# A change to a kernel

A Trainium2 kernel in Tile for eight cores. Each change is traced through the code before it is run; then its result is given, and at the end why.

## The inputs

From the reference program:

~~~python
D_MODEL = 1024
BATCH = 1
SEQ = 512
DEPTH = 1
HEAD_DIM = 64
N_HEADS = D_MODEL // HEAD_DIM
SB_HEADS = N_HEADS // 4
SWA_HEADS = N_HEADS // 2
SWA_KV_HEADS = SWA_HEADS // 4
MOBA_HEADS = N_HEADS - SB_HEADS - SWA_HEADS
SB_W = SB_HEADS * HEAD_DIM
SWA_W = SWA_HEADS * HEAD_DIM
SWA_KV_W = SWA_KV_HEADS * HEAD_DIM
MOBA_W = MOBA_HEADS * HEAD_DIM
MIX_W = SB_W + SWA_W + MOBA_W
IN_W = 3 * SB_W + SWA_W + 2 * SWA_KV_W + 3 * MOBA_W
Q_BLOCK = 128
WINDOW = 128
MOBA_BLOCK = 256
MOBA_TOPK = 3
NUM_BUCKETS = 32
MAX_DISTANCE = 128
BIAS_HEADS = SWA_HEADS + MOBA_HEADS
N_EXPERTS = 32
TOP_K = 4
D_FF = D_MODEL
SWIGLU_LIMIT = 7.0
SWIGLU_ALPHA = 1.702
MOE_BLOCK = 256
EPS = 1e-6
NEG = -1e30
kernel_name = "hymba_style_sb_swa_moba_moe_trunk"
_drawn_inputs = setup_float32
def setup_float32(seed: int = 0) -> dict:
    key = jax.random.key(0)
    ks = jax.random.split(key, 20)
    f32 = jnp.float32
    nrm = lambda k, shape, s: jax.random.normal(k, shape, f32) * s
    return {
        "x": nrm(ks[0], (BATCH, SEQ, D_MODEL), 1.0),
        "c": nrm(ks[1], (BATCH, D_MODEL), 1.0),
        "w_in": nrm(ks[2], (DEPTH, D_MODEL, IN_W), D_MODEL ** -0.5),
        "w_out": nrm(ks[3], (DEPTH, MIX_W, D_MODEL), MIX_W ** -0.5),
        "g_norm_mix": 1.0 + nrm(ks[4], (DEPTH, D_MODEL), 0.1),
        "g_norm_ffn": 1.0 + nrm(ks[5], (DEPTH, D_MODEL), 0.1),
        "g_group": 1.0 + nrm(ks[6], (DEPTH, MIX_W), 0.1),
        "w_mod": nrm(ks[7], (DEPTH, D_MODEL, 6 * D_MODEL), 0.5 * D_MODEL ** -0.5),
        "b_mod": nrm(ks[8], (DEPTH, 6 * D_MODEL), 0.02),
        "swa_sinks": nrm(ks[9], (DEPTH, SWA_HEADS), 1.0),
        "rel_bias": nrm(ks[10], (NUM_BUCKETS, BIAS_HEADS), 0.5),
        "w_router": nrm(ks[11], (DEPTH, D_MODEL, N_EXPERTS), D_MODEL ** -0.5),
        "b_router": nrm(ks[12], (DEPTH, N_EXPERTS), 0.01),
        "w_gate_up": nrm(ks[13], (DEPTH, N_EXPERTS, D_MODEL, 2 * D_FF), D_MODEL ** -0.5),
        "b_gate_up": nrm(ks[14], (DEPTH, N_EXPERTS, 2 * D_FF), 0.02),
        "w_down": nrm(ks[15], (DEPTH, N_EXPERTS, D_FF, D_MODEL), D_FF ** -0.5),
        "b_down": nrm(ks[16], (DEPTH, N_EXPERTS, D_MODEL), 0.02),
        "g_final": 1.0 + nrm(ks[17], (D_MODEL,), 0.1),
    }
def setup_float32(seed=0):
    import zlib
    import numpy as np
    out = dict(_drawn_inputs(seed))
    spreads = {}
    factors = {'swa_sinks': 4.415, 'b_router': 5.638, 'b_gate_up': 8.0, 'b_down': 8.0}
    for name, (base, spread) in spreads.items():
        noise = np.random.default_rng([zlib.crc32(name.encode()), seed]).standard_normal(out[name].shape)
        drawn = base * np.exp(spread * noise) if base else spread * noise
        out[name] = __import__('jax').numpy.asarray(drawn.astype(out[name].dtype))
    for name, factor in factors.items():
        out[name] = (out[name] * factor).astype(out[name].dtype)
    return out
def setup_inputs():
    return {k: jnp.asarray(v).astype(jnp.bfloat16) for k, v in setup_float32(0).items()}
~~~

## The kernel

This version passes the check below. Parts that the changes do not touch are left out, as marked.

~~~python
import math
import ml_dtypes
import numpy as np
import concourse.bass as bass
from concourse import mybir
from concourse.kernels.custom_comms.mesh import (
    tile_mesh_allgather_device,
    tile_mesh_alltoall_device,
)
BF = mybir.dt.bfloat16
F32 = mybir.dt.float32
I32 = mybir.dt.int32
AF = mybir.ActivationFunctionType
ALU = mybir.AluOpType
AX = mybir.AxisListType
C3 = ("core_a", "core_b", "hbm")
GROUPS = [list(range(8))]
NEGV = -1e30
EPS = 1e-6
P = 128
CAP = 96
JCAP = 72
N0 = 11
N1 = 6
def input_shard_spec():
    return {
        "c": (None, C3),
        "w_mod": (None, C3, None),
        "w_out": (None, None, "hbm"),
        "g_norm_ffn": (None, "hbm"),
        "g_final": ("hbm",),
        "swa_sinks": (None, C3),
    }
def _bucket(n):
    n = np.maximum(n, 0)
    nf = np.maximum(n, 1).astype(np.float32)
    large = 16 + (np.log(nf / np.float32(16)) / np.float32(math.log(8.0)) * np.float32(16)).astype(np.int32)
    return np.where(n < 16, n, np.minimum(large, 31))
def _bias_select():
    out = np.zeros((8, 33, 1152), np.float32)
    for pid in range(8):
        h = pid % 2
        for m in range(384):
            d = 255 - m
            if 0 <= d < 128:
                out[pid, _bucket(np.array(d)), m] = 1.0
            else:
                out[pid, 32, m] = NEGV
        for m in range(768):
            d = 510 + h - m
            if d >= 0:
                out[pid, _bucket(np.array(d)), 384 + m] = 1.0
            else:
                out[pid, 32, 384 + m] = NEGV
    return out
def _sb_mask():
    out = np.zeros((8, P, 768), np.float32)
    p = np.arange(P)[:, None]
    for pid in range(8):
        h = pid % 2
        i = np.arange(256)[None, :]
        for kb in range(2):
            out[pid, :, kb * 256:(kb + 1) * 256] = np.where(128 * kb + p < 2 * i + h, 0.0, NEGV)
        i = np.arange(128, 256)[None, :]
        for kb in range(2, 4):
            o = 512 + (kb - 2) * 128
            out[pid, :, o:o + 128] = np.where(128 * kb + p < 2 * i + h, 0.0, NEGV)
    return out
def _consts():
    k = np.arange(P)[:, None]
    m = np.arange(P)[None, :]
    cols = [
        (k == m),
        (k + m == P - 1),
        -(k >= m).astype(np.float32),
        (k < m),
        np.broadcast_to(m, (P, P)),
    ]
    return np.concatenate([np.asarray(c, np.float32) for c in cols], axis=1)
def kernel(tc, ins, outs):
    nc = tc.nc
    out = outs[0]
    bf = ml_dtypes.bfloat16
    pid = nc.partition_id()
    hd = pid // 2
    hh = pid % 2
    par = pid // 4
    csel = nc.inline_tensor(np.stack([np.tile(np.array([1.0 - (r % 2), r % 2, r, 0.0]), (P, 1)) for r in range(8)]).astype(np.float32), name="csel")
    cbias = nc.inline_tensor(_bias_select().astype(bf), name="cbias")
    cmask = nc.inline_tensor(_sb_mask().astype(bf), name="cmask")
    cov = nc.inline_tensor(np.concatenate([np.arange(32)[:, None], np.zeros((32, 2)), np.eye(32), np.tile(CAP + JCAP * np.arange(6), (32, 1)), np.tile(8 * np.arange(4), (32, 1))], 1).astype(np.float32), name="cov")
    cmat = nc.inline_tensor(_consts().astype(bf), name="cmat")
    scr = nc.dram_tensor("bias_scratch", [1, 1152], BF)
    def dep(a, b):
        tc.add_manual_dep(a.ins, b.ins.name, mybir.DependencyInfo(mybir.DependencyClass.Sync, mybir.DependencyReason.DATA), reason="dma throttle")
    def rsq(dst, src):
        nc.gpsimd.tensor_scalar(out=dst, in0=src, scalar1=EPS, scalar2=None, op0=ALU.add)
        nc.gpsimd.tensor_tensor(out=dst, in0=dst, in1=mhalf[:] if len(dst.shape) == 2 else mhalf[:].unsqueeze(2).to_broadcast([P, 4, 2]), op=ALU.pow)
# ... lines 99 to 102 left out
    def wload(dst, src, after=None):
# ... lines 104 to 111 left out
        for _ in range(2):
# ... lines 113 to 119 left out
    with es:
        cst = es.enter_context(tc.sbuf_pool(name="cst", bufs=1))
        w01 = es.enter_context(tc.sbuf_pool(name="w01", bufs=2))
        cm = cst.tile([P, 5 * P], BF, name="cm")
        ident, anti, ntri, stri, iota = [cm[:, i * P:(i + 1) * P] for i in range(5)]
        cones = cst.tile([P, 2 * P + 2], BF, name="cones")
# ... lines 126 to 128 left out
        wz = cst.tile([P, 512], BF, name="wz")
        nc.gpsimd.memset(wz[:], 0.0)
        def warm(dst, n, lhs=None, rhs=None, after=None):
            for _ in range(n):
                w_ = tc.keep_in_program_order(nc.tensor.matmul(dst, lhsT=wz[:, 0:P] if lhs is None else lhs, rhs=wz[:] if rhs is None else rhs, start=True, stop=True))
                if after is not None:
                    dep(w_, after)
                    after = None
        hsel = cst.tile([P, 4], F32, name="hsel")
        x2 = cst.tile([P, 512], F32, name="x2")
        gfin = cst.tile([P, 512], BF, name="gfin")
        modT = cst.tile([P, 48], F32, name="modT")
        rb = cst.tile([P, 32], F32, name="rb")
        bT = cst.tile([P, 96], F32, name="bT")
        covt = cst.tile([32, 45], F32, name="covt")
        u_all = cst.tile([P, 8, 512], BF, name="u_all")
        r_all = cst.tile([P, 8, 34], F32, name="r_all")
        halfm = cst.tile([P, 16], F32, name="halfm")
# ... lines 147 to 149 left out
        def release(n, after=None):
            for _ in range(min(n, len(pend))):
                wload(*pend.pop(0), after)
                after = None
        def load_expert(idx, pool, halves=False, lazy=False):
            put = (lambda d_, s_: pend.append((d_, s_))) if lazy else wload
            sg = ins["w_gate_up"][0, bass.ds(idx, 1)].rearrange("e (k p) f -> p (e k) f", p=P)
            sd = ins["w_down"][0, bass.ds(idx, 1)].rearrange("e (k p) f -> p (e k) f", p=P)
            gu = [[None, None], [None, None]]
            dn = [None, None]
            for hf in range(2):
                for which in range(2):
                    w = pool.tile([P, 8, 512], BF, name=f"gu{hf}{which}")
                    for k in (0, 4):
                        put(w[:, k:k + 4, :], sg[:, k:k + 4, which * 1024 + hf * 512:which * 1024 + hf * 512 + 512])
                    gu[hf][which] = w
            for hf in range(2):
                w = pool.tile([P, 8, 512], BF, name=f"dn{hf}")
                for k in (0, 4):
# ... lines 169 to 172 left out
                    put(w[:, k:k + 4, :], sd[:, k:k + 4, hf * 512:hf * 512 + 512])
                dn[hf] = w
            return gu, dn
        es4 = es.enter_context(contextlib.ExitStack())
        with tc.sbuf_pool(name="att", bufs=1) as at, tc.psum_pool(name="psA", bufs=1) as ps, contextlib.ExitStack() as es3, contextlib.ExitStack() as es2:
            def bank(tag, dt=F32):
                return ps.tile([P, 512 if dt == F32 else 1024], dt, name=tag, bufs={"z": 2, "s": 4, "t": 2}[tag])
            er = es2.enter_context(tc.sbuf_pool(name="early", bufs=1))
            ct = er.tile([P, 1], BF, name="ct")
            nc.sync.dma_start(out=ct[:], in_=ins["c"][0].rearrange("(p o) -> p o", o=1))
            wmod = er.tile([P, 6144], BF, name="wmod")
            nc.sync.dma_start(out=wmod[:, 0:2048], in_=ins["w_mod"][0][:, 0:2048])
            nc.sync.dma_start(out=cm[:, 0:P], in_=cmat[:, 0:P])
            vec = er.tile([60, P], BF, name="vec")
# ... lines 187 to 189 left out
            xt = er.tile([P, 4, 1024], BF, name="xt")
# ... lines 191 to 193 left out
            tcol = at.tile([33, 2], BF, name="tcol")
# ... lines 195 to 197 left out
            cb = er.tile([33, 1152], BF, name="cb")
            nc.sync.dma_start(out=cb[:], in_=cbias[bass.ds(pid, 1)].rearrange("a p t -> (a p) t"))
            win = er.tile([P, 8, 576], BF, name="win")
# ... lines 201 to 205 left out
            cact = at.tile([P, 1], BF, name="cact")
            nc.scalar.activation(cact[:], ct[:], AF.Silu)
            tc.keep_in_program_order(nc.scalar.preload_act_table_set("natural_log_exp_and_others"))
            vecT = at.tile([P, 60], F32, name="vecT")
            bmodT = vecT[:, 0:48]
            def mod_mine(c0, c1, tag, keep=False):
                n = c1 - c0
                pm = bank("t")
                for j in range(n):
                    m_ = nc.tensor.matmul(pm[:, j:j + 1], lhsT=wmod[:, (c0 + j) * P:(c0 + j + 1) * P], rhs=cact[:], start=True, stop=True)
                    if keep and j == 0:
                        tc.keep_in_program_order(m_)
                mine = at.tile([P, n], F32, name=f"mine{tag}")
                cp = nc.vector.tensor_copy(mine[:], pm[:, 0:n])
                allm = at.tile([P, 8, n], F32, name=f"allm{tag}")
                tile_mesh_allgather_device(tc, allm[:], mine[:], "R p f -> S p R f", replica_groups=GROUPS)
                return cp, allm
            _, alla = mod_mine(0, 16, "a")
# ... lines 224 to 229 left out
            A1 = at.tile([P, 8], F32, name="A1")
            a1i = nc.vector.scalar_tensor_tensor(out=A1[:], in0=modT[:, 8:16], scalar=1.0, in1=vecT[:, 48:56], op0=ALU.add, op1=ALU.mult)
            ssq = at.tile([P, 4], F32, name="ssq")
            xn = xt
            junk = er.tile([P, 1024], BF, name="junk")
            junk2 = er.tile([P, 1024], BF, name="junk2")
            rstd = at.tile([P, 4], F32, name="rstd")
            epsb = cst.tile([P, 1], F32, name="epsb")
            nc.vector.memset(epsb[:], EPS)
            mhalf = cst.tile([P, 4], F32, name="mhalf")
            nc.vector.memset(mhalf[:], -0.5)
            hT = er.tile([P, 8, 512], BF, name="hT")
# ... lines 242 to 262 left out
            vrow = er.tile([1, 1152], BF, name="vrow")
# ... lines 264 to 267 left out
            ggrow = er.tile([16, 64], BF, name="ggrow")
# ... lines 269 to 271 left out
            nmsb = at.tile([P, 768], BF, name="nmsb")
            nc.sync.dma_start(out=nmsb[:], in_=cmask[bass.ds(pid, 1)].rearrange("a p t -> (a p) t"))
            sinkc = at.tile([P, 1], BF, name="sinkc")
            nc.sync.dma_start(out=sinkc[:], in_=ins["swa_sinks"][0:1, 0:1].to_broadcast([P, 1]))
            tc.keep_in_program_order(nc.sync.dma_start(out=scr[:, :], in_=vrow[:]))
            bsw = at.tile([P, 256], BF, name="bsw")
            bmb = at.tile([P, 768], BF, name="bmb")
            scf = scr[:, :]
            def hankel(off, step, n):
                return bass.AP(tensor=scf.tensor, offset=off, ap=[[step, P], [1, n]])
            wo = at.tile([P, 8, 512], BF, name="wo")
# ... lines 283 to 286 left out
            xres = at.tile([P, 512], BF, name="xres")
            small.append((xres[:], ins["x"][0].rearrange("(t p) d -> t p d", p=P)[bass.ds(hd, 1), :, bass.ds(hh * 512, 512)].rearrange("a p d -> (a p) d")))
            wr = at.tile([P, 8, 32], BF, name="wr")
            small.append((wr[:], ins["w_router"][0].rearrange("(k p) e -> p k e", p=P)))
            wrh = at.tile([P, 4, 32], BF, name="wrh")
            small.append((wrh[:], ins["w_router"][0].rearrange("(a k p) e -> a p k e", p=P, k=4)[bass.ds(hh, 1)].rearrange("a p k e -> (a p) k e")))
            brb = at.tile([P, 32], BF, name="brb")
            small.append((brb[:], ins["b_router"][0:1, :].to_broadcast([P, 32])))
            small.append((gfin[:], ins["g_final"][:].unsqueeze(0).to_broadcast([P, 512])))
            bgu = at.tile([96, P], BF, name="bgu")
# ... lines 297 to 310 left out
            recv = at.tile([P, 8, P], BF, name="recv")
            qs = at.tile([P, 256], BF, name="qs")
            kk = at.tile([P, 512], BF, name="kk")
            qw = at.tile([64, 512], BF, name="qw")
            kw = at.tile([64, 512], BF, name="kw")
            v = at.tile([P, 4, 192], BF, name="v")
            def projT(c0, rhs, n):
                pp = bank("s")
                for o in range(0, n, 256):
                    for k in range(8):
                        nc.tensor.matmul(pp[:, o:o + 256], lhsT=win[:, k, c0:c0 + P], rhs=rhs(k, o), start=k == 0, stop=k == 7)
                return pp
# ... lines 323 to 330 left out
            sinkc32 = at.tile([P, 1], F32, name="sinkc32")
# ... lines 332 to 335 left out
            half = at.tile([P, 32], F32, name="half")
            nc.gpsimd.tensor_scalar(out=half[:], in0=modT[:, 16:48], scalar1=hsel[:, 0:1], scalar2=None, op0=ALU.mult)
            half2 = at.tile([P, 32], F32, name="half2")
            nc.gpsimd.tensor_scalar(out=half2[:], in0=modT[:, 16:48], scalar1=hsel[:, 1:2], scalar2=None, op0=ALU.mult)
            hv, hv2 = [a[:].rearrange("p (q h k) -> p q h k", h=2, k=4) for a in (half, half2)]
            nc.gpsimd.tensor_tensor(out=halfm[:].rearrange("p (q k) -> p q k", k=4), in0=hv[:, :, 0], in1=hv2[:, :, 1], op=ALU.add)
            A2h = at.tile([P, 4], F32, name="A2h")
# ... lines 343 to 345 left out
            for n_, col in enumerate((gt1h, A2h[:])):
                dg = at.tile([P, 4, P], BF, name=f"dg{n_}")
# ... lines 348 to 350 left out
            shb = at.tile([P, 8], BF, name="shb")
# ... lines 352 to 362 left out
            ggT = at.tile([P, 8], F32, name="ggT")
# ... lines 364 to 385 left out
            es2.close()
            w2 = es4.enter_context(tc.sbuf_pool(name="w2", bufs=1, side="right", reuse_waits="tile"))
            lt = es3.enter_context(tc.sbuf_pool(name="late", bufs=1))
            ea = lt.tile([P, 768], F32, name="ea")
            sp = lt.tile([P, 768], BF, name="sp")
            nmx = lt.tile([P, 8], F32, name="nmx")
            mx = lt.tile([P, 4], F32, name="mx")
            sm = lt.tile([P, 8], F32, name="sm")
            es_ = lt.tile([P, 4], F32, name="es_")
# ... lines 395 to 398 left out
            pm = lt.tile([P, 768], BF, name="pm")
# ... lines 400 to 409 left out
            pw = lt.tile([P, 4, 256], BF, name="pw")
# ... lines 411 to 425 left out
            aT = lt.tile([P, 768], BF, name="aT")
            nc.scalar.activation(aT[:, 0:512], za[:, :], AF.Exp)
            nc.scalar.activation(aT[:, 512:768], zb[:, 0:256], AF.Exp)
            gt1b = lt.tile([P, 512], BF, name="gt1b")
            A2b = lt.tile([P, 512], F32, name="A2b")
# ... lines 431 to 439 left out
            pmT = lt.tile([P, 6, P], BF, name="pmT")
# ... lines 441 to 444 left out
            pwT = lt.tile([P, 8, P], BF, name="pwT")
# ... lines 446 to 450 left out
            src = lt.tile([P, 8, P], BF, name="src")
            srcv = src[:].rearrange("p (t d) f -> p d t f", d=2)
            def to_src(dst, s):
                nc.vector.tensor_copy(dst[:, 0], s)
                nc.vector.tensor_copy(dst[:, 1], dst[:, 0])
# ... lines 456 to 476 left out
            rrow = lt.tile([1, 64], BF, name="rrow")
# ... lines 478 to 491 left out
            for j in range(4):
                wg_ = nc.vector.tensor_tensor(out=wo[:, 2 * j:2 * j + 2, :], in0=wo[:, 2 * j:2 * j + 2, :], in1=gt1b[:].unsqueeze(1).to_broadcast([P, 2, 512]), op=ALU.mult)
                dep(wg_, src_i)
            release(N1, src_i)
            tile_mesh_alltoall_device(tc, recv[:], src[:], replica_groups=GROUPS)
            sq = lt.tile([P, 4, 256], BF, name="pw")[:].rearrange("p a b -> p (a b)").rearrange("p (a b) -> p a b", b=P)
            mg = lt.tile([P, 8, P], BF, name="pwT")
# ... lines 499 to 504 left out
            def lhs(a, g, j):
                return a[64:128, j, :] if g == 2 else a[0:64, 4 * g + j, :]
# ... lines 507 to 513 left out
            rs = lt.tile([P, 4], F32, name="rs")
# ... lines 515 to 525 left out
            pay = lt.tile([P, 512], BF, name="pay")
            payf = lt.tile([P, 34], F32, name="payf")
            uT = lt.tile([P, 768], BF, name="sp")
            ujunk = lt.tile([P, 768], BF, name="aT")
            nc.vector.tensor_tensor(out=pay[:, 0:512], in0=x2[:], in1=A2b[:], op=ALU.mult)
            tile_mesh_allgather_device(tc, u_all[:], pay[:], "R p f -> S p R f", replica_groups=GROUPS, stream="half0")
            nc.scalar.activation(ujunk[:, 0:512], x2[:], AF.Square, accum_out=payf[:, 32:33])
            nc.vector.memset(payf[:, 33:34], 0.0)
# ... lines 534 to 540 left out
            pay_i = nc.vector.tensor_copy(payf[:, 0:32], pl[:, 0:32])
            tile_mesh_allgather_device(tc, r_all[:], payf[:], "R p f -> S p R f", replica_groups=GROUPS, stream="half1")
            gate = lt.tile([P, 1], F32, name="gate")
            gate_i = tc.keep_in_program_order(nc.gpsimd.memset(gate[:], 0.0))
            release(24, gate_i)
        moe = es.enter_context(tc.sbuf_pool(name="moe", bufs=1, reuse_waits="tile"))
        psm = es.enter_context(tc.psum_pool(name="psM", bufs=2))
        wt[2] = load_expert(pid * 4 + 2, w2)
        wt[3] = load_expert(pid * 4 + 3, w01)
        ufv = r_all[:].rearrange("p (t d) f -> p t d f", d=2)
        tiny = lambda n, name, dt=F32: moe.tile([P] + list(n), dt, name=name)
# ... lines 552 to 556 left out
        L = tiny([4, 32], "L")
        nc.vector.tensor_tensor(out=L[:], in0=lg[:, :, 0:32], in1=rst2[:].unsqueeze(2).to_broadcast([P, 4, 32]), op=ALU.mult)
        nc.vector.tensor_tensor(out=L[:], in0=L[:], in1=rb[:].unsqueeze(1).to_broadcast([P, 4, 32]), op=ALU.add)
        m8 = tiny([4, 8], "m8")
        for t in range(4):
            nc.vector.max(out=m8[:, t, :], in_=L[:, t, :])
        mk = tiny([1, 4, 32], "mk", BF)
        nc.vector.tensor_tensor(out=mk[:, 0], in0=L[:], in1=m8[:, :, 3:4].to_broadcast([P, 4, 32]), op=ALU.is_ge)
        warm(psm.tile([P, 512], F32, name="gu", bufs=4)[:, :], 9, rhs=u_all[:, 7, :])
        pp = psm.tile([P, 512], F32, name="g")
        nc.tensor.matmul(pp[:, 0:128], lhsT=stri, rhs=mk[:, 0].rearrange("p a b -> p (a b)"), start=True, stop=False, skip_group_check=True)
        for t in range(3):
            nc.tensor.matmul(pp[:, (t + 1) * 32:128], lhsT=ones, rhs=mk[:, 0, t:t + 1, :].to_broadcast([P, 3 - t, 32]), start=False, stop=t == 2, skip_group_check=True)
        posp = tiny([4, 32], "posp")
        nc.vector.scalar_tensor_tensor(out=posp[:], in0=pp[:, 0:128].rearrange("p (a b) -> p a b", a=4), scalar=1.0, in1=mk[:, 0], op0=ALU.add, op1=ALU.mult)
        poso = tiny([4, 4], "poso")
        nc.vector.tensor_scalar(out=poso[:], in0=posp[:, :, bass.ds(pid * 4, 4)], scalar1=-1.0, scalar2=None, op0=ALU.add)
        ex = tiny([4, 40], "ex")
        nc.vector.tensor_tensor(out=ex[:, :, 0:32], in0=L[:], in1=m8[:, :, 0:1].to_broadcast([P, 4, 32]), op=ALU.subtract)
        nc.vector.tensor_tensor(out=ex[:, :, 32:40], in0=m8[:], in1=m8[:, :, 0:1].to_broadcast([P, 4, 8]), op=ALU.subtract)
        nc.scalar.activation(ex[:], ex[:], AF.Exp)
        tc.keep_in_program_order(nc.scalar.preload_act_table_set("sigmoid_and_others"))
        wsum = tiny([4], "wsum")
        nc.vector.tensor_reduce(out=wsum[:], in_=ex[:, :, 32:36], axis=AX.X, op=ALU.add)
        nc.vector.reciprocal(wsum[:], wsum[:])
        wts = tiny([4, 32], "wts")
        nc.vector.tensor_tensor(out=wts[:], in0=ex[:, :, 0:32], in1=wsum[:].unsqueeze(2).to_broadcast([P, 4, 32]), op=ALU.mult)
        wtso = tiny([4, 4], "wtso")
        nc.vector.tensor_copy(wtso[:], wts[:, :, bass.ds(pid * 4, 4)])
        ow4 = tiny([4, 4 * CAP], "ow4", BF)
        yT4 = tiny([8, 4 * CAP], "yT4", BF)
        def mm4(pairs, rhs, cap, n, loop):
            if loop:
                with tc.For_i(0, 4) as i4:
                    for pg, wf in pairs:
                        for k in range(n):
                            nc.tensor.matmul(pg[:, bass.ds(i4 * cap, cap)], lhsT=wf(k, bass.ds(i4 * P, P)), rhs=rhs(k), start=k == 0, stop=k == n - 1, skip_group_check=True)
                return
            for pg, wf in pairs:
                for i4 in range(4):
                    for k in range(n):
                        nc.tensor.matmul(pg[:, i4 * cap:(i4 + 1) * cap], lhsT=wf(k, slice(i4 * P, (i4 + 1) * P)), rhs=rhs(k), start=k == 0, stop=k == n - 1, skip_group_check=True)
        def v4(pg, cap):
            return pg[:, 0:4 * cap].rearrange("p (a b) -> p a b", a=4)
        def stage_a(pos, w, sfx="", pool=moe, cap=CAP, ow=None):
            oh = pool.tile([P, 4, cap], BF, name="oh" + sfx, bufs=2 if not sfx else 1)
            if ow is None:
                ow = pool.tile([P, 4, cap], BF, name="ow" + sfx, bufs=1)
            for t in range(4):
                nc.vector.tensor_scalar(out=oh[:, t, :], in0=iota[:, 0:cap], scalar1=pos[t], scalar2=rst2[:, t:t + 1], op0=ALU.is_equal, op1=ALU.mult)
            for t in range(4):
                nc.vector.tensor_scalar(out=ow[:, t, :], in0=iota[:, 0:cap], scalar1=pos[t], scalar2=w[t], op0=ALU.is_equal, op1=ALU.mult)
            xT = pool.tile([P, 8, cap], BF, name="xT" + sfx, bufs=2 if not sfx else 1)
            for hf in range(2):
                pgt = psm.tile([P, 512], F32, name="g")
                mm4([(pgt, lambda t, sl, hf=hf: u_all[:, 2 * t + hf, sl])], lambda t: oh[:, t, :], cap, 4, sfx == "x")
                pg = v4(pgt, cap)
                if hf == 0:
                    for d4 in range(4):
                        nc.scalar.activation(xT[:, d4, :], pg[:, d4, :], AF.Identity, bias=modT[:, 24 + d4:25 + d4])
                else:
                    nc.vector.tensor_tensor(out=xT[:, 4:8, :], in0=pg, in1=modT[:, 28:32].unsqueeze(2).to_broadcast([P, 4, cap]), op=ALU.add)
            return xT, ow
        def stage_b(xT, groups, sfx="", pool=moe, cap=CAP):
            g = pool.tile([P, 8, cap], BF, name="gt" + sfx, bufs=2 if not sfx else 1)
            u = pool.tile([P, 8, cap], BF, name="ut" + sfx, bufs=1)
            sg = pool.tile([P, 8, cap], BF, name="sg" + sfx, bufs=1)
            for hf, (wg, wu, b1, b2) in enumerate(groups):
                hs = slice(hf * 4, hf * 4 + 4)
                pgs = {}
                if sfx == "x":
                    pgs = [psm.tile([P, 512], F32, name="gu", bufs=4) for _ in range(2)]
                    mm4([(p_, lambda k, sl, w=w: w[:, k, sl]) for p_, w in zip(pgs, (wg, wu))], lambda k: xT[:, k, :], cap, 8, True)
                for n_, (dst, w, b) in enumerate(((g, wg, b1), (u, wu, b2))):
                    if sfx == "x":
                        pg = pgs[n_]
                    else:
                        pg = psm.tile([P, 512], F32, name="gu", bufs=4)
                        mm4([(pg, lambda k, sl, w=w: w[:, k, sl])], lambda k: xT[:, k, :], cap, 8, False)
                    nc.vector.tensor_tensor(out=dst[:, hs], in0=v4(pg, cap), in1=b.unsqueeze(2).to_broadcast([P, 4, cap]), op=ALU.add)
                    if dst is g:
                        nc.vector.tensor_scalar(out=g[:, hs], in0=g[:, hs], scalar1=7.0, scalar2=None, op0=ALU.min)
                        nc.scalar.activation(sg[:, hs], g[:, hs], AF.Sigmoid, scale=1.702)
                        nc.vector.tensor_tensor(out=g[:, hs], in0=g[:, hs], in1=sg[:, hs], op=ALU.mult)
                nc.vector.tensor_scalar(out=u[:, hs], in0=u[:, hs], scalar1=8.0, scalar2=-6.0, op0=ALU.min, op1=ALU.max)
                nc.vector.tensor_tensor(out=g[:, hs], in0=u[:, hs], in1=g[:, hs], op=ALU.mult)
            return g
        def stage_c(g, dn, b2, yT):
            for hf in range(2):
                py = psm.tile([P, 4, CAP], F32, name="gu", bufs=4)
                for d4 in range(4):
                    for f in range(8):
                        nc.tensor.matmul(py[:, d4, :], lhsT=dn[hf][:, f, d4 * P:(d4 + 1) * P], rhs=g[:, f, :], start=f == 0, stop=f == 7, skip_group_check=True)
                for d4 in range(4):
                    d = hf * 4 + d4
                    if hf == 0:
                        nc.scalar.activation(yT[:, d, :], py[:, d4, :], AF.Identity, bias=b2[:, d:d + 1], scale=modT[:, 40 + d:41 + d])
                    else:
                        nc.vector.tensor_scalar(out=yT[:, d, :], in0=py[:, d4, :], scalar1=modT[:, 40 + d:41 + d], scalar2=b2[:, d:d + 1], op0=ALU.mult, op1=ALU.add)
        def stage_d(s):
            cs = slice(s * P, (s + 1) * P)
            owT = moe.tile([P, 512], BF, name=f"owT{s}")
            y = moe.tile([P, 1024], BF, name=f"y{s}")
            pt = psm.tile([P, 1024], BF, name="g")
            for t in range(4):
                nc.tensor.transpose(pt[:, t * P:(t + 1) * P], ow4[:, t, cs], ident)
            nc.vector.tensor_copy(owT[:], pt[:, 0:512])
            pt = psm.tile([P, 1024], BF, name="y")
            for d in range(8):
                nc.tensor.transpose(pt[:, d * P:(d + 1) * P], yT4[:, d, cs], ident)
            nc.scalar.copy(y[:], pt[:, :])
            return owT, y
        def part(ow_y, d8):
            return ow_y[0][:, (d8 // 2) * P:(d8 // 2 + 1) * P], ow_y[1][:, (d8 % 2) * 512:(d8 % 2) * 512 + 512]
        col = lambda ap, e: [ap[:, t, e:e + 1] for t in range(4)]
        bg = lambda e: bT[:, e * 16:(e + 1) * 16]
        bg2 = tiny([4, 8], "bg2")
        nc.gpsimd.tensor_tensor(out=bg2[:], in0=bT[:, 64:96].rearrange("p (e d) -> p e d", d=8), in1=modT[:, 40:48].unsqueeze(1).to_broadcast([P, 4, 8]), op=ALU.mult)
        bdn = lambda e: bg2[:, e]
        tiles = {}
        sl4 = lambda i: slice(i * CAP, (i + 1) * CAP)
        tiles[0] = stage_a(col(poso, 0), col(wtso, 0), ow=ow4[:, :, sl4(0)])
        po = psm.tile([P, 512], F32, name="y")
        for t in range(4):
            nc.tensor.matmul(po[0:32, 0:1], lhsT=mk[:, 0, t, :], rhs=ones[:, 0:1], start=t == 0, stop=t == 3)
        over = moe.tile([32, 6], F32, name="over")
        nc.vector.tensor_tensor(out=over[:], in0=covt[:, 35:41], in1=po[0:32, 0:1].to_broadcast([32, 6]), op=ALU.is_lt)
        nov = moe.tile([32, 1], F32, name="nov")
        nc.vector.tensor_reduce(out=nov[:], in_=over[:], axis=AX.X, op=ALU.add)
        novb = moe.tile([32, 1], BF, name="novb")
        nc.vector.tensor_copy(novb[:], nov[:])
        po = psm.tile([P, 512], F32, name="y")
        nc.tensor.matmul(po[0:32, 0:1], lhsT=stri[0:32, 0:32], rhs=novb[:], start=True, stop=True)
        nc.tensor.matmul(po[:, 1:2], lhsT=ones[0:32, :], rhs=novb[:], start=True, stop=True)
        jstart = moe.tile([32, 1], F32, name="jstart")
        nc.vector.tensor_copy(jstart[:], po[0:32, 0:1])
        rnd = moe.tile([1, 6], F32, name="rnd")
        nc.vector.tensor_tensor(out=rnd[:, 0:4], in0=covt[0:1, 41:45], in1=po[0:1, 1:2].to_broadcast([1, 4]), op=ALU.is_lt)
        nc.vector.tensor_reduce(out=rnd[:, 5:6], in_=rnd[:, 0:4], axis=AX.X, op=ALU.add)
        nrnd = moe.tile([1, 1], I32, name="nrnd")
        nc.vector.tensor_copy(nrnd[:], rnd[:, 5:6])
        jcur = moe.tile([32, 1], F32, name="jcur")
        nc.vector.tensor_copy(jcur[:], hsel[0:32, 2:3])
        def groups(gu, b):
            return [(gu[hf][0], gu[hf][1], b[:, hf * 4:hf * 4 + 4], b[:, 8 + hf * 4:12 + hf * 4]) for hf in range(2)]
        def job(pool, sfx):
            t32 = lambda n, name, dt=F32: pool.tile([32, n], dt, name=name + sfx)
            pt_ = lambda n, name, dt=F32: pool.tile([P] + list(n), dt, name=name + sfx)
            d = t32(1, "jd")
            nc.vector.tensor_tensor(out=d[:], in0=jcur[:], in1=jstart[:], op=ALU.subtract)
            s1 = t32(1, "js")
            nc.vector.tensor_tensor(out=s1[:], in0=d[:], in1=nov[:], op=ALU.is_lt)
            sel = t32(1, "jsel")
            nc.vector.scalar_tensor_tensor(out=sel[:], in0=d[:], scalar=0.0, in1=s1[:], op0=ALU.is_ge, op1=ALU.mult)
            selb = t32(P, "jselb", BF)
            nc.vector.tensor_copy(selb[:], sel[:].to_broadcast([32, P]))
            rhs = t32(35, "jrhs", BF)
            nc.vector.tensor_copy(rhs[:], covt[:, 0:35])
            nc.vector.tensor_copy(rhs[:, 1:2], d[:])
            pj = psm.tile([P, 512], F32, name="y")
            nc.tensor.matmul(pj[:, 0:35], lhsT=selb[:], rhs=rhs[:], start=True, stop=True)
            jv = pt_([35], "jv")
            nc.vector.tensor_copy(jv[:], pj[:, 0:35])
            je = pool.tile([1, 1], I32, name="je" + sfx)
            nc.vector.tensor_copy(je[:], jv[0:1, 0:1])
            ereg = nc.values_load(je[0:1, 0:1], engines=[mybir.EngineType.SP, mybir.EngineType.Pool], min_val=0, max_val=31, skip_runtime_bounds_check_because="the index of one of 32 experts")
            bj = pool.tile([24, P], BF, name="bj" + sfx)
            nc.gpsimd.dma_start(out=bj[0:16, :], in_=ins["b_gate_up"][0, bass.ds(ereg, 1)].rearrange("e (a b) -> (e a) b", b=P))
            nc.gpsimd.dma_start(out=bj[16:24, :], in_=ins["b_down"][0, bass.ds(ereg, 1)].rearrange("e (a b) -> (e a) b", b=P))
            gu, dn = load_expert(ereg, w01, halves=True)
            sl = jv[:, 3:35].unsqueeze(1).to_broadcast([P, 4, 32])
            tmp = pt_([4, 32], "jtmp")
            jp = pt_([4], "jp")
            jw = pt_([4], "jw")
            off = pt_([1], "joff")
            nc.vector.tensor_scalar(out=off[:], in0=jv[:, 1:2], scalar1=-float(JCAP), scalar2=-float(CAP) - 1.0, op0=ALU.mult, op1=ALU.add)
            nc.vector.tensor_tensor(out=tmp[:], in0=posp[:], in1=sl, op=ALU.mult)
            nc.vector.tensor_reduce(out=jp[:], in_=tmp[:], axis=AX.X, op=ALU.add)
            nc.vector.tensor_scalar(out=jp[:], in0=jp[:], scalar1=off[:], scalar2=None, op0=ALU.add)
            nc.vector.tensor_tensor(out=tmp[:], in0=wts[:], in1=sl, op=ALU.mult)
            nc.vector.tensor_reduce(out=jw[:], in_=tmp[:], axis=AX.X, op=ALU.add)
            pb = psm.tile([P, 1024], BF, name="y")
            nc.tensor.transpose(pb[:, 0:24], bj[:], ident[0:24, 0:24])
            bjT = pt_([24], "bjT")
            nc.vector.tensor_copy(bjT[:, 0:8], pb[:, 0:8])
            nc.vector.tensor_scalar(out=bjT[:, 8:16], in0=pb[:, 8:16], scalar1=1.0, scalar2=None, op0=ALU.add)
            nc.vector.tensor_tensor(out=bjT[:, 16:24], in0=pb[:, 16:24], in1=modT[:, 40:48], op=ALU.mult)
            c1 = lambda ap: [ap[:, t:t + 1] for t in range(4)]
            return c1(jp), c1(jw), groups(gu, bjT[:, 0:16]), dn, bjT
        def job_down(g, ow, dn, bjT, sfx, pool):
            owT = pool.tile([JCAP, 512], BF, name="owTj" + sfx)
            pt = psm.tile([P, 1024], BF, name="g")
            for t in range(4):
                nc.tensor.transpose(pt[0:JCAP, t * P:(t + 1) * P], ow[:, t, :], ident)
            nc.vector.tensor_copy(owT[:], pt[0:JCAP, 0:512])
            ys = []
            for c in range(2):
                yT = pool.tile([P, 4, JCAP], BF, name=f"yTj{c}" + sfx)
                y = pool.tile([JCAP, 512], BF, name=f"yj{c}" + sfx)
                py = psm.tile([P, 512], F32, name="gu", bufs=4)[:, 0:4 * JCAP].rearrange("p (a b) -> p a b", a=4)
                ds_ = [hf * 4 + c * 2 + i for hf in range(2) for i in range(2)]
                for n_, d in enumerate(ds_):
                    for f in range(8):
                        nc.tensor.matmul(py[:, n_, 0:JCAP], lhsT=dn[c][:, f, n_ * P:(n_ + 1) * P], rhs=g[:, f, :], start=f == 0, stop=f == 7, skip_group_check=True)
                for n_, d in enumerate(ds_):
                    if n_ % 2 == 0:
                        nc.scalar.activation(yT[:, n_, :], py[:, n_, 0:JCAP], AF.Identity, bias=bjT[:, 16 + d:17 + d], scale=modT[:, 40 + d:41 + d])
                    else:
                        nc.vector.tensor_scalar(out=yT[:, n_, :], in0=py[:, n_, 0:JCAP], scalar1=modT[:, 40 + d:41 + d], scalar2=bjT[:, 16 + d:17 + d], op0=ALU.mult, op1=ALU.add)
                ys.append((yT, y))
            for c in range(2):
                yT, y = ys[c]
                pt = psm.tile([P, 1024], BF, name="y")
                for n_ in range(4):
                    nc.tensor.transpose(pt[0:JCAP, n_ * P:(n_ + 1) * P], yT[:, n_, :], ident)
                if c == 0:
                    nc.vector.tensor_copy(y[:], pt[0:JCAP, 0:512])
                else:
                    nc.scalar.copy(y[:], pt[0:JCAP, 0:512])
            return owT, ys[0][1], ys[1][1]
        def round_down(g, ow, dn, bjT, pool):
            owT = pool.tile([JCAP, 512], BF, name="owTjx")
            y = pool.tile([JCAP, 1024], BF, name="yjx")
            yT = pool.tile([P, 8, JCAP], BF, name="yTjx")
            pt = psm.tile([P, 1024], BF, name="g")
            for t in range(4):
                nc.tensor.transpose(pt[0:JCAP, t * P:(t + 1) * P], ow[:, t, :], ident)
            nc.vector.tensor_copy(owT[:], pt[0:JCAP, 0:512])
            pys = [psm.tile([P, 512], F32, name="gu", bufs=4) for _ in range(2)]
            mm4([(p_, lambda f, sl, w=w: w[:, f, sl]) for p_, w in zip(pys, dn)], lambda f: g[:, f, :], JCAP, 8, True)
            for d in range(8):
                nc.vector.tensor_scalar(out=yT[:, d, :], in0=v4(pys[d // 2 % 2], JCAP)[:, d // 4 * 2 + d % 2, :], scalar1=modT[:, 40 + d:41 + d], scalar2=bjT[:, 16 + d:17 + d], op0=ALU.mult, op1=ALU.add)
            pt = psm.tile([P, 1024], BF, name="y")
            for d in range(8):
                nc.tensor.transpose(pt[0:JCAP, d * P:(d + 1) * P], yT[:, d, :], ident)
            nc.vector.tensor_copy(y[:], pt[0:JCAP, :])
            return owT, y
        def job_part(o, c, d8):
            return o[0][:, (d8 // 2) * P:(d8 // 2 + 1) * P], o[1 + c][:, (d8 % 2) * 256:(d8 % 2) * 256 + 256]
        act, oy = {}, {}
        for i in range(4):
            gu, dn = wt[i]
            act[i] = stage_b(tiles[i][0], groups(gu, bg(i)))
            if i == 0:
                jobp = job(moe, "")
            if i < 3:
                tiles[i + 1] = stage_a(col(poso, i + 1), col(wtso, i + 1), ow=ow4[:, :, sl4(i + 1)])
            else:
                tiles[4] = stage_a(jobp[0], jobp[1], "j", moe, JCAP)
            if i > 1:
                oy[i - 2] = stage_d(i - 2)
            stage_c(act[i], dn, bdn(i), yT4[:, :, sl4(i)])
            if i == 2:
                es4.close()
                fp = es.enter_context(tc.sbuf_pool(name="fin", bufs=1, side="right", reuse_waits="tile"))
                tiny = lambda n, name, dt=F32: fp.tile([P] + list(n), dt, name=name)
                acc = tiny([8, 512], "acc", BF)
        oy[2] = stage_d(2)
        for d8 in range(8):
            pc = psm.tile([P, 512], F32, name="g" if d8 % 2 else "y")
            for e in range(3):
                l, r_ = part(oy[e], d8)
                nc.tensor.matmul(pc[:, :], lhsT=l, rhs=r_, start=e == 0, stop=e == 2)
            if d8 % 2:
                nc.scalar.copy(acc[:, d8, :], pc[:, :])
            else:
                nc.vector.tensor_copy(acc[:, d8, :], pc[:, :])
        gj = stage_b(tiles[4][0], jobp[2], "j", moe, JCAP)
        nr = nc.values_load(nrnd[0:1, 0:1], min_val=0, max_val=4, skip_runtime_bounds_check_because="2048 assignments fill at most 21 jobs, eight a round")
        with tc.If(nr > 1):
            with tc.For_i(1, nr):
                nc.vector.tensor_scalar(out=jcur[:], in0=jcur[:], scalar1=8.0, scalar2=None, op0=ALU.add)
                jp, jw, grp, dn, bj_ = job(fp, "x")
                xT, ow = stage_a(jp, jw, "x", fp, JCAP)
                o = round_down(stage_b(xT, grp, "x", fp, JCAP), ow, dn, bj_, fp)
                for d8 in range(8):
                    pc = psm.tile([P, 512], F32, name="g")
                    l, r_ = part(o, d8)
                    nc.tensor.matmul(pc[:, :], lhsT=l, rhs=r_, start=True, stop=True)
                    nc.vector.tensor_tensor(out=acc[:, d8, :], in0=acc[:, d8, :], in1=pc[:, :], op=ALU.add)
        rcv = tiny([8, 512], "rcv", BF)
        tile_mesh_alltoall_device(tc, rcv[:], acc[:], replica_groups=GROUPS)
        oj = job_down(gj, tiles[4][1], jobp[3], jobp[4], "", moe)
        accj = [tiny([8, 256], f"accj{c}", BF) for c in range(2)]
        rcvj = [tiny([8, 256], f"rcvj{c}", BF) for c in range(2)]
        for c in range(2):
            for d4 in range(4):
                pc = psm.tile([P, 512], F32, name="g" if d4 % 2 else "y")
                for h in range(2):
                    l, r_ = job_part(oj, c, 2 * d4 + h)
                    nc.tensor.matmul(pc[:, h * 256:(h + 1) * 256], lhsT=l, rhs=r_, start=True, stop=True)
                dst = accj[c][:, 2 * d4:2 * d4 + 2, :].rearrange("p a b -> p (a b)")
                if d4 % 2:
                    nc.scalar.copy(dst, pc[:, :])
                else:
                    nc.vector.tensor_copy(dst, pc[:, :])
        for c in range(2):
            tile_mesh_alltoall_device(tc, rcvj[c][:], accj[c][:], replica_groups=GROUPS, stream=f"half{c}")
        pf = [psm.tile([P, 512], F32, name="gu", bufs=4) for _ in range(2)]
        for c in range(2):
            for r in range(8):
                nc.tensor.matmul(pf[c][:, 0:256], lhsT=ident, rhs=rcv[:, r, c * 256:(c + 1) * 256], start=r == 0, stop=False)
        x3 = [tiny([256], f"x3{c}") for c in range(2)]
        fin = [tiny([256], f"fin{c}", BF) for c in range(2)]
        fall = [tiny([8, 512], "acc", BF)[:].rearrange("p a b -> p (a b)")[:, 0:2048].rearrange("p (a b) -> p a b", b=256), tiny([8, 256], "fall1", BF)[:]]
        ss = tiny([4], "ss")
        sall = tiny([8, 4], "sall")
        nc.vector.memset(ss[:], 0.0)
        for c in range(2):
            cs = slice(c * 256, c * 256 + 256)
            for r in range(8):
                nc.tensor.matmul(pf[c][:, 0:256], lhsT=ident, rhs=rcvj[c][:, r, :], start=False, stop=r == 7)
            nc.vector.tensor_tensor(out=x3[c][:], in0=pf[c][:, 0:256], in1=x2[:, cs], op=ALU.add)
            sq_i = nc.scalar.activation(pf[c][:, 256:512], x3[c][:], AF.Square, accum_out=ss[:, c:c + 1])
            fin_i = nc.vector.tensor_tensor(out=fin[c][:], in0=x3[c][:], in1=gfin[:, cs], op=ALU.mult)
            if c == 1:
                dep(fin_i, sq_i)
            if c == 1:
                tc.keep_in_program_order(nc.scalar.preload_act_table_set("natural_log_exp_and_others"))
                tile_mesh_allgather_device(tc, sall[:], ss[:], "R p f -> S p R f", replica_groups=GROUPS)
            tile_mesh_allgather_device(tc, fall[c], fin[c][:], "R p f -> S p R f", replica_groups=GROUPS, stream=f"half{c}")
        fs = tiny([4], "fs")
        nc.vector.tensor_reduce(out=fs[:], in_=sall[:].rearrange("p (t d) f -> p t (d f)", d=2), axis=AX.X, op=ALU.add)
        nc.scalar.activation(fs[:], fs[:], AF.Ln, bias=epsb[:], scale=1.0 / 1024)
        nc.scalar.activation(fs[:], fs[:], AF.Exp, scale=-0.5)
        ov = out[0].rearrange("(t p) (h c f) -> c p t h f", p=P, h=2, c=2)
        for c in range(2):
            ob = tiny([8, 256], f"accj{c}", BF)
            for t in range(4):
                sl = slice(2 * t, 2 * t + 2)
                nc.vector.tensor_scalar(out=ob[:, sl, :], in0=fall[c][:, sl, :], scalar1=fs[:, t:t + 1], scalar2=None, op0=ALU.mult)
                (nc.sync if t % 2 else nc.scalar).dma_start(out=ov[c][:, t], in_=ob[:, sl, :])
~~~

## The check

Each version is built for the chip and then run in the instruction-level simulator with its race detector on. The run must end, and the outputs must be finite and agree with the reference within bounds. A version can fail by a data race, a semaphore race, a deadlock, NaN or inf, wrong values, a read of memory that it has not written, or a refusal by the build. The simulator fills memory that was never written with NaN and refuses most reads of bytes that still belong to an earlier tile. Tile gives a tile its slot at its first write; tiles of one tag take their slots in the order in which the code first writes them, while other ready work may be reordered; a deadlock over slots is found when the kernel is built.

## Change 1, to the kernel above

~~~diff
--- before.py
+++ after.py
@@ -21,7 +21,7 @@
 CAP = 96
 JCAP = 72
 N0 = 11
-N1 = 6
+N1 = 5
 def input_shard_spec():
     return {
         "c": (None, C3),
@@ -625,7 +625,7 @@
                 hs = slice(hf * 4, hf * 4 + 4)
                 pgs = {}
                 if sfx == "x":
-                    pgs = [psm.tile([P, 512], F32, name="gu", bufs=4) for _ in range(2)]
+                    pgs = [psm.tile([P, 512], F32, name="g") for _ in range(2)]
                     mm4([(p_, lambda k, sl, w=w: w[:, k, sl]) for p_, w in zip(pgs, (wg, wu))], lambda k: xT[:, k, :], cap, 8, True)
                 for n_, (dst, w, b) in enumerate(((g, wg, b1), (u, wu, b2))):
                     if sfx == "x":
@@ -782,7 +782,7 @@
             for t in range(4):
                 nc.tensor.transpose(pt[0:JCAP, t * P:(t + 1) * P], ow[:, t, :], ident)
             nc.vector.tensor_copy(owT[:], pt[0:JCAP, 0:512])
-            pys = [psm.tile([P, 512], F32, name="gu", bufs=4) for _ in range(2)]
+            pys = [psm.tile([P, 512], F32, name="g") for _ in range(2)]
             mm4([(p_, lambda f, sl, w=w: w[:, f, sl]) for p_, w in zip(pys, dn)], lambda f: g[:, f, :], JCAP, 8, True)
             for d in range(8):
                 nc.vector.tensor_scalar(out=yT[:, d, :], in0=v4(pys[d // 2 % 2], JCAP)[:, d // 4 * 2 + d % 2, :], scalar1=modT[:, 40 + d:41 + d], scalar2=bjT[:, 16 + d:17 + d], op0=ALU.mult, op1=ALU.add)
@@ -821,21 +821,9 @@
                 nc.scalar.copy(acc[:, d8, :], pc[:, :])
             else:
                 nc.vector.tensor_copy(acc[:, d8, :], pc[:, :])
-        gj = stage_b(tiles[4][0], jobp[2], "j", moe, JCAP)
-        nr = nc.values_load(nrnd[0:1, 0:1], min_val=0, max_val=4, skip_runtime_bounds_check_because="2048 assignments fill at most 21 jobs, eight a round")
-        with tc.If(nr > 1):
-            with tc.For_i(1, nr):
-                nc.vector.tensor_scalar(out=jcur[:], in0=jcur[:], scalar1=8.0, scalar2=None, op0=ALU.add)
-                jp, jw, grp, dn, bj_ = job(fp, "x")
-                xT, ow = stage_a(jp, jw, "x", fp, JCAP)
-                o = round_down(stage_b(xT, grp, "x", fp, JCAP), ow, dn, bj_, fp)
-                for d8 in range(8):
-                    pc = psm.tile([P, 512], F32, name="g")
-                    l, r_ = part(o, d8)
-                    nc.tensor.matmul(pc[:, :], lhsT=l, rhs=r_, start=True, stop=True)
-                    nc.vector.tensor_tensor(out=acc[:, d8, :], in0=acc[:, d8, :], in1=pc[:, :], op=ALU.add)
         rcv = tiny([8, 512], "rcv", BF)
         tile_mesh_alltoall_device(tc, rcv[:], acc[:], replica_groups=GROUPS)
+        gj = stage_b(tiles[4][0], jobp[2], "j", moe, JCAP)
         oj = job_down(gj, tiles[4][1], jobp[3], jobp[4], "", moe)
         accj = [tiny([8, 256], f"accj{c}", BF) for c in range(2)]
         rcvj = [tiny([8, 256], f"rcvj{c}", BF) for c in range(2)]
@@ -850,12 +838,25 @@
                     nc.scalar.copy(dst, pc[:, :])
                 else:
                     nc.vector.tensor_copy(dst, pc[:, :])
-        for c in range(2):
-            tile_mesh_alltoall_device(tc, rcvj[c][:], accj[c][:], replica_groups=GROUPS, stream=f"half{c}")
         pf = [psm.tile([P, 512], F32, name="gu", bufs=4) for _ in range(2)]
         for c in range(2):
             for r in range(8):
                 nc.tensor.matmul(pf[c][:, 0:256], lhsT=ident, rhs=rcv[:, r, c * 256:(c + 1) * 256], start=r == 0, stop=False)
+        nr = nc.values_load(nrnd[0:1, 0:1], min_val=0, max_val=4, skip_runtime_bounds_check_because="2048 assignments fill at most 21 jobs, eight a round")
+        with tc.If(nr > 1):
+            with tc.For_i(1, nr):
+                nc.vector.tensor_scalar(out=jcur[:], in0=jcur[:], scalar1=8.0, scalar2=None, op0=ALU.add)
+                jp, jw, grp, dn, bj_ = job(fp, "x")
+                xT, ow = stage_a(jp, jw, "x", fp, JCAP)
+                o = round_down(stage_b(xT, grp, "x", fp, JCAP), ow, dn, bj_, fp)
+                for d8 in range(8):
+                    pc = psm.tile([P, 512], F32, name="g")
+                    l, r_ = part(o, d8)
+                    nc.tensor.matmul(pc[:, :], lhsT=l, rhs=r_, start=True, stop=True)
+                    for c in range(2):
+                        nc.vector.tensor_tensor(out=accj[c][:, d8, :], in0=accj[c][:, d8, :], in1=pc[:, c * 256:(c + 1) * 256], op=ALU.add)
+        for c in range(2):
+            tile_mesh_alltoall_device(tc, rcvj[c][:], accj[c][:], replica_groups=GROUPS, stream=f"half{c}")
         x3 = [tiny([256], f"x3{c}") for c in range(2)]
         fin = [tiny([256], f"fin{c}", BF) for c in range(2)]
         fall = [tiny([8, 512], "acc", BF)[:].rearrange("p a b -> p (a b)")[:, 0:2048].rearrange("p (a b) -> p a b", b=256), tiny([8, 256], "fall1", BF)[:]]
~~~

### Trace

1. Hunks in order.
- `N1` 6→5: number of weight loads released after `src_i`.
- `stage_b`, "x" branch: `pgs` moves from tag "gu" (4 banks) to "g" (default 2).
- `round_down`: `pys` moves likewise to "g".
- The `nr` load and its `If`/`For_i` leave their place before `rcv`; `gj = stage_b(... "j" ...)` now follows the `rcv` all-to-all.
- The loop returns after the first `pf` matmuls. It adds `pc` halves into `accj[c][:, d8, :]` rather than into `acc`. Both `rcvj` exchanges follow it.

2. Does `N1` lose a load? One expert puts 8 gate/up pieces and 4 down pieces, so two lazy experts would make 24. `release` uses `min(n, len(pend))`, and `release(24, gate_i)` drains up to 24 later. One load taken away at `src_i` is picked up there. The parts of `load_expert` and `wload` left out are not judged. The hunk shifts timing only.

3. PSUM count: "g" 2 + "gu" 4 + "y" 2 = 8 banks, as before. A [P,512] F32 tile is 2048 bytes, one bank, the same as a [P,1024] BF tile.

4. Can two live `pgs` exhaust "g"? In one round, `stage_a` writes two `pgt`; hf 0 is read by four ACT activations, hf 1 by a DVE add. Both reads make xT, which the first `pgs` matmuls need. The hf 0 `pgs` then take both slots; the g add reads one and the u add the other, both issued before the hf 1 `mm4`. The hf 1 pair takes the slots again. `round_down`'s `pt` follows those reads; its copy to `owT` precedes the `pys` loop, and `pys` takes two. All eight `yT` operations read `pys` before the `y` transposes, and the first `pc` needs `y`. No tile waits on a later tile's reader, so no slot cycle forms.

5. Do the four i4 groups damage each other in one bank? Group i4 covers columns i4*72 to i4*72+71, the last ending at 287. Each start clears bits of the whole bank × quadrants, not data, per the Trainium skill's PSUM page; the previous group has already finished all 8 k steps. `pgs[0]` and `pgs[1]` sit in separate banks. Closed.

6. Is the open `pf` sum disturbed by the loop? `pf` receives r=0 with start=True through r=7, all stop=False, then the loop runs, then `rcvj` adds with start=False. The loop body uses "y" (`pj`, `pb`, the `round_down` `pt`) and "g" (`pgt`, `pgs`, `pt`, `pys`, `pc`). With both hunks applied, no "gu" tile is made on the x path. The bits belong to physical banks, so `pf`'s bits and data survive. Without the tag change the loop would have asked for the other two "gu" banks; now it asks for none.

7. "gu" tiles made after the `rcv` exchange: `gj` makes four, `job_down` two, `pf` two. Every one of the first six is read into SBUF before `pf` needs its slot.

8. Are the column halves right? `pc` for d8 has token block d8//2 and columns (d8%2)*512 onward. `accj[c]` at index 2*d4+h holds job columns h*256 of `yj{c}`, whose d values are hf*4+c*2+i: c=0 gives 0,1,4,5; c=1 gives 2,3,6,7. Thus h=1, c=1 means columns 768 to 1023. For d8=1, c=1, `pc[:, 256:512]` is 512+256 = 768 to 1023. At d8=0, c=0 both are 0 to 255; at d8=7 the half is again 1. They match.

9. Is the add legal and initialized? DVE reads one PSUM operand and one SBUF operand, both [P,256], and writes SBUF bf16. For each c, d4=0..3 wrote all eight rows of `accj` before the `If`, by DVE or ACT copies Tile orders. The `rcvj` exchange reads afterwards.

10. Does the loop lose a sum by following the `rcv` exchange? `acc` is no longer changed after being sent; the round's result travels in `accj`→`rcvj`→`pf`. Every assignment is still added once. `nr` derives from gathered router data, so all cores should take the same number of rounds; `hsel[:,2]` merely selects each core's job.

11. Could the `rcv` exchange be in flight over the loop's semaphore resets? The `pf` matmuls, written before the `If`, read all eight `rcv` rows, so they await the arrival, likely before the loop. The outgoing reads of `acc` concern a tile the loop no longer touches. The exchange's internals are unprinted.

12. Do w01 loads overwrite live weights? `gj` and `job_down` read the first job's gu and dn before the loop. Tags reused by `ereg` loads wait for release. `moe` inputs `posp`, `wts`, `nov`, `jstart`, `jcur` keep their sole slots; fin tags are unchanged.

13. Forecast: pass. The riskiest access is the accumulation left open in `pf` across the loop; it closes with `name="g"` in both x-path allocations.

Verdict before the run: it passes the check (chance of passing: 83 in 100).

### Result

The version passed the check.

## Why change 1 passed

A near version deadlocked:

~~~text
concourse.bass_interp.DeadlockException: Deadlock detected!
Tile gu_2664 (needed by I-2535, BassTileConditionalBlock from kernel.py::846) is waiting for a slot of tag 'gu' (without tag= or offset=, a tile's tag is its name) of pool 'psM' (bufs=4); only 2 of that tag's slots are held (by gu_2510, gu_2511), but this control-flow block can't start until as many are free as its body uses.
If the tiles on a line above must be live at the same time, raise bufs= for their tag or give some of them another tag.
[cut]
~~~

From that version to this one:

~~~diff
--- before.py
+++ after.py
@@ -626,5 +626,5 @@
                 pgs = {}
                 if sfx == "x":
-                    pgs = [psm.tile([P, 512], F32, name="gu", bufs=4) for _ in range(2)]
+                    pgs = [psm.tile([P, 512], F32, name="g") for _ in range(2)]
                     mm4([(p_, lambda k, sl, w=w: w[:, k, sl]) for p_, w in zip(pgs, (wg, wu))], lambda k: xT[:, k, :], cap, 8, True)
                 for n_, (dst, w, b) in enumerate(((g, wg, b1), (u, wu, b2))):
@@ -783,5 +783,5 @@
                 nc.tensor.transpose(pt[0:JCAP, t * P:(t + 1) * P], ow[:, t, :], ident)
             nc.vector.tensor_copy(owT[:], pt[0:JCAP, 0:512])
-            pys = [psm.tile([P, 512], F32, name="gu", bufs=4) for _ in range(2)]
+            pys = [psm.tile([P, 512], F32, name="g") for _ in range(2)]
             mm4([(p_, lambda f, sl, w=w: w[:, f, sl]) for p_, w in zip(pys, dn)], lambda f: g[:, f, :], JCAP, 8, True)
             for d in range(8):
~~~

The place most likely to break is the moved loop. `pf` now takes two "gu" banks before `with tc.If(nr > 1):`, and their sums stay open (`stop=False`) until the `rcvj` matmuls after it.

The message states the deciding rule: "this control-flow block can't start until as many are free as its body uses". In the near version `pgs` and `pys` in the body were also "gu" tiles (`bufs=4`). The message shows `gu_2664` needed by `BassTileConditionalBlock`, with two slots held by `gu_2510` and `gu_2511`. By the printed code these are the two `pf` tiles, the only "gu" tiles that are written before the block and still used after it. Their last reader, the `x3` add, follows the exchange of `accj`, which the block writes. So the block waits for slots that are freed only after it. The body makes six "gu" tiles (four `pgs`, two `pys`); the printed part of the message does not give the count demanded, but two free slots were not enough.

With `name="g"` at both places the body asks "gu" for nothing. Its PSUM tags are "g" and "y", and every tile of those made before the block is read by operations that do not depend on the block. The open sum keeps its own two banks.

On a chip. No chip run of this version is shown, and a pass in the simulator leaves that open.

The trace in hindsight. The forecast was right. Step 6 decided it: "no "gu" tile is made on the x path", and "Without the tag change the loop would have asked for the other two "gu" banks". The second clause is false in its count: two slots were free and the block still could not start, so the body's six "gu" tiles made it ask for more than the other two.

Step 4 tests slots only tile by tile inside one round; it does not state the rule for the whole block, but its conclusion holds.

Step 7 is right: `gj` makes four and `job_down` makes two, one per c, so these six, made after the `rcv` exchange, precede `pf`, and each is read before `pf` needs its slot. No step but that clause of step 6 is shown false.

Step 2 rested on left-out `wload` lines; step 11 on the unprinted exchange. The pass settles both for the simulator only on the paths that the run executed.

To carry over. When a Tile control-flow block is moved between the first write and the last read of PSUM tiles, list the tags its body uses: the block starts only when the slots its body needs are free, so a tile held across it must not starve a tag that the body uses.
